# A change to a kernel

A Trainium2 kernel in Tile for eight cores. Each change is traced through the code before it is run; then its result is given, and at the end why.

## The inputs

From the reference program:

~~~python
D_MODEL = 2048
BATCH = 1
SEQ = 256
DEPTH = 2
CHUNK = 64
N_MIXERS = 2
N_HGRN_LAYERS = (DEPTH + 1) // 2
N_GMLP_LAYERS = DEPTH // 2
HGRN_EXPAND = 128
HGRN_HEADS = D_MODEL // HGRN_EXPAND
FORGET_DIM = HGRN_HEADS * HGRN_EXPAND
HGRN_HEAD_V = D_MODEL // HGRN_HEADS
HGRN_IN_WIDTH = 2 * FORGET_DIM + 2 * D_MODEL
GMLP_BLOCK = 128
GMLP_HALF = D_MODEL
GMLP_GROUPS = 16
GMLP_GROUP_DIM = GMLP_HALF // GMLP_GROUPS
D_FF = 4 * D_MODEL
NORM_EPS = 1e-6
kernel_name = "hgrn2_gmlp_interleaved_trunk"
_drawn_inputs = setup_float32
def setup_float32(seed: int = 0) -> dict:
    key = jax.random.key(0)
    ks = jax.random.split(key, 16)
    f32 = jnp.float32
    nrm = lambda k, shape, scale: jax.random.normal(k, shape, f32) * scale
    return {
        "x": nrm(ks[0], (BATCH, SEQ, D_MODEL), 1.0),
        "norm_mix": 1.0 + nrm(ks[1], (DEPTH, D_MODEL), 0.05),
        "norm_mlp": 1.0 + nrm(ks[2], (DEPTH, D_MODEL), 0.05),
        "final_norm": 1.0 + nrm(ks[3], (D_MODEL,), 0.05),
        "hgrn_w_in": nrm(ks[4], (N_HGRN_LAYERS, D_MODEL, HGRN_IN_WIDTH), D_MODEL ** -0.5),
        "hgrn_w_out": nrm(ks[5], (N_HGRN_LAYERS, D_MODEL, D_MODEL), D_MODEL ** -0.5),
        "hgrn_g_norm": 1.0 + nrm(ks[6], (N_HGRN_LAYERS, HGRN_HEAD_V), 0.05),
        "hgrn_lb_logits": nrm(ks[7], (DEPTH + 1, FORGET_DIM), 0.5),
        "gmlp_w_in": nrm(ks[8], (N_GMLP_LAYERS, D_MODEL, 2 * GMLP_HALF), D_MODEL ** -0.5),
        "gmlp_w_out": nrm(ks[9], (N_GMLP_LAYERS, GMLP_HALF, D_MODEL), GMLP_HALF ** -0.5),
        "gmlp_ln_gain": 1.0 + nrm(ks[10], (N_GMLP_LAYERS, GMLP_HALF), 0.05),
        "gmlp_ln_bias": nrm(ks[11], (N_GMLP_LAYERS, GMLP_HALF), 0.02),
        "gmlp_w_spatial": nrm(ks[12], (N_GMLP_LAYERS, GMLP_GROUPS, GMLP_BLOCK, GMLP_BLOCK), GMLP_BLOCK ** -0.5),
        "gmlp_b_spatial": 1.0 + nrm(ks[13], (N_GMLP_LAYERS, GMLP_GROUPS, GMLP_BLOCK), 0.1),
        "mlp_w1": nrm(ks[14], (DEPTH, D_MODEL, D_FF), D_MODEL ** -0.5),
        "mlp_w2": nrm(ks[15], (DEPTH, D_FF, D_MODEL), D_FF ** -0.5),
    }
def setup_float32(seed=0):
    import zlib
    import numpy as np
    out = dict(_drawn_inputs(seed))
    spreads = {}
    factors = {'gmlp_ln_gain': 3.694, 'gmlp_ln_bias': 8.0}
    for name, (base, spread) in spreads.items():
        noise = np.random.default_rng([zlib.crc32(name.encode()), seed]).standard_normal(out[name].shape)
        drawn = base * np.exp(spread * noise) if base else spread * noise
        out[name] = __import__('jax').numpy.asarray(drawn.astype(out[name].dtype))
    for name, factor in factors.items():
        out[name] = (out[name] * factor).astype(out[name].dtype)
    return out
def setup_inputs():
    return {k: jnp.asarray(v).astype(jnp.bfloat16) for k, v in setup_float32(0).items()}
~~~

## The kernel

This version passes the check below. Parts that the changes do not touch are left out, as marked.

~~~python
from concourse import mybir, masks
import concourse.bass as bass
import heapq
ACT = mybir.ActivationFunctionType
OP = mybir.AluOpType
F32 = mybir.dt.float32
BF16 = mybir.dt.bfloat16
I32 = mybir.dt.int32
AX = mybir.AxisListType
EPS = 1e-6
C8 = ("core_a", "core_b", "hbm")
def input_shard_spec():
    return {
        "norm_mlp": (None, C8),
        "final_norm": (C8,),
        "hgrn_w_out": (None, None, C8),
        "hgrn_lb_logits": (None, C8),
        "gmlp_w_out": (None, None, C8),
        "gmlp_ln_gain": (None, C8),
        "gmlp_ln_bias": (None, C8),
        "gmlp_w_spatial": (None, C8, None, None),
        "gmlp_b_spatial": (None, C8, None),
# ... lines 23 to 25 left out
def kernel(tc, ins, outs):
# ... lines 27 to 29 left out
    V, S, P, T = nc.vector, nc.scalar, nc.gpsimd, nc.tensor
    DEP = mybir.DependencyInfo(mybir.DependencyClass.Sync, mybir.DependencyReason.DATA)
# ... lines 32 to 34 left out
    def pump(n=1, gate=None):
        for _ in range(min(n, len(pend))):
            _, out_ap, in_ap, small = pend.pop(0)
            d = nc.sync.dma_start(out=out_ap, in_=in_ap)
            if small:
                continue
            if len(wq) >= st["pace"]:
                tc.add_manual_dep(d.ins, wq[-st["pace"]].ins.name, DEP, reason="pace")
            if gate is not None:
                tc.add_manual_dep(d.ins, gate.ins.name, DEP, reason="gate")
                gate = None
            wq.append(d)
    def need(key):
        while any(e[0] == key for e in pend):
            pump()
    def wdma(out_ap, in_ap, key=None, small=False):
        pend.append((key, out_ap, in_ap, small))
# ... lines 52 to 57 left out
    ):
        def mm():
            return pp.tile([128, 512], F32, name="mm", tag="mm", bufs=5)
        def sm():
            return pp.tile([128, 512], F32, name="sm", tag="sm", bufs=3)
        def smb():
            return pp.tile([128, 1024], BF16, name="smb", tag="sm", bufs=3)
        S.preload_act_table_set("natural_log_exp_and_others")
        rmx = ap.tile([18, 128], BF16, name="rmx")
        S.dma_start(out=rmx[0:16, :], in_=ins["norm_mix"][0, :].rearrange("(k p) -> k p", p=128))
        xf_t = wp.tile([128, 16384], BF16, name="xf", tag="W", bufs=3)
        xf = xf_t[:, 0:4096].rearrange("p (c h f) -> p c h f", c=2, h=2)
        for hf in range(2):
# ... lines 71 to 73 left out
        rows = ap.tile([32, 128], BF16, name="rows")
        R_MLP, R_LB, R_GN, R_LNG = 0, 4, 10, 11
        S.dma_start(out=rows[4:10, :], in_=ins["hgrn_lb_logits"][:, :].rearrange("l (m p) -> (l m) p", p=128))
        S.dma_start(out=rows[0:4, :], in_=ins["norm_mlp"][:, :].rearrange("l (m p) -> (l m) p", p=128))
        S.dma_start(out=rows[10:11, :], in_=ins["hgrn_g_norm"][:, :])
        S.dma_start(out=rows[11:13, :], in_=ins["gmlp_ln_gain"][:, :].rearrange("l (m p) -> (l m) p", p=128))
        w_in = wp.tile([128, 4, 16, 256], BF16, name="w_in", tag="W", bufs=3)
        def load_wo(src, name, ks=range(0, 16, 4), t=None):
            if t is None:
                t = wp.tile([128, 16, 256], BF16, name=name, tag="WO", bufs=2)
            for k in ks:
                wdma(t[:, k:k + 4, :], src[0, 128 * k:128 * (k + 4), :].rearrange("(k p) f -> p k f", p=128), name)
            return t
        def load_w1(l):
            t = wp.tile([128, 16, 1024], BF16, name=f"w1_{l}", tag="W", bufs=3)
            for c in range(0, 1024, 256):
                for k in range(0, 16, 4):
                    wdma(t[:, k:k + 4, c:c + 256],
                         ins["mlp_w1"][l, 128 * k:128 * (k + 4), c:c + 256].rearrange("(k p) f -> p k f", p=128), ("w1", l, c // 256))
            return t
        def load_w2(l):
            t = wp.tile([128, 8, 2048], BF16, name=f"w2_{l}", tag="W", bufs=3)
            for c in range(0, 2048, 256):
                for k in range(0, 8, 4):
                    wdma(t[:, k:k + 4, c:c + 256],
                         ins["mlp_w2"][l, 128 * k:128 * (k + 4), c:c + 256].rearrange("(k p) f -> p k f", p=128), ("w2", l, c // 256))
            return t
        xo = ap.tile([128, 2, 256], BF16, name="xo")
        for qi, qo in enumerate((1, 0, 2, 3)):
            if qi == 2:
                wdma(rmx[16:18, :], ins["norm_mix"][1, bass.ds(pid * 256, 256)].rearrange("(k p) -> k p", p=128), small=True)
                for hf in range(2):
                    wdma(xo[:, hf, :], ins["x"][0, 128 * hf:128 * hf + 128, bass.ds(pid * 256, 256)], small=True)
            for k in range(0, 16, 4):
                wdma(w_in[:, qi, k:k + 4, :],
                     ins["hgrn_w_in"][0, 128 * k:128 * (k + 4), bass.ds(pid * 256 + 2048 * qo, 256)].rearrange("(k p) f -> p k f", p=128))
        pump(99)
        w_out = load_wo(ins["hgrn_w_out"], "w_out")
        wsp = ap.tile([128, 2, 128], BF16, name="wsp")
        wdma(wsp[:], ins["gmlp_w_spatial"][0, :, :, :].rearrange("g t s -> t g s"), small=True)
        brow = ap.tile([1, 2, 128], BF16, name="brow")
        wdma(brow[:], ins["gmlp_b_spatial"][0:1, :, :], small=True)
        lnb = ap.tile([128, 256], BF16, name="lnb")
        wdma(lnb[:], ins["gmlp_ln_bias"][0:1, :].broadcast_to([128, 256]), small=True)
        grow = ap.tile([128, 256], BF16, name="grow")
        wdma(grow[:], ins["final_norm"][:].rearrange("(o f) -> o f", o=1).broadcast_to([128, 256]), small=True)
        w1 = [load_w1(0), None]
        w2 = [load_w2(0), None]
        pump(999)
        identb = ap.tile([128, 128], BF16, name="identb")
        masks.make_identity(nc, identb[:])
        hp_cm = tc.sbuf_pool(name="hg", bufs=1)
        onesb = ap.tile([128, 512], BF16, name="onesb")
        V.memset(onesb[:], 1.0)
        onesf = ap.tile([128, 128], F32, name="onesf")
        V.memset(onesf[:], 1.0)
        epst = ap.tile([128, 1], F32, name="epst")
        V.memset(epst[:], EPS)
        mhalf = ap.tile([128, 1], F32, name="mhalf")
        V.memset(mhalf[:], -0.5)
        mone = ap.tile([128, 1], F32, name="mone")
        V.memset(mone[:], -1.0)
        identf = ap.tile([128, 128], F32, name="identf")
        V.tensor_copy(out=identf[:], in_=identb[:])
        def halves(t):
            return [t[:, 2048 * hf:2048 * hf + 2048].rearrange("p (r f) -> p r f", r=8) for hf in range(2)]
        xs_t = [ap.tile([128, 4096], BF16, name=f"xs{i}") for i in range(3)]
        xs = [halves(t) for t in xs_t]
        xT = xs_t[1][:].rearrange("p (k t) -> p k t", k=16)
        xsm = [ap.tile([128, 8, 2], F32, name=f"xsm{i}") for i in range(11)]
        shared = [t[:] for t in xs_t] + [t[:] for t in xsm]
        with tc.collective(replica_groups=[list(range(8))], shared_outs=shared, sems=40) as cc:
            def ag(dst, src, **how):
                s = cc.sems[st["sem"]]
                st["sem"] += 1
                inc = cc.remote_dma_broadcast_einops(dst, src, remote_sem=s, **(how or {"repeat": "R p f -> S p R f"}))
                cc.wait_inc(s, inc, acquire=[dst])
            def a2a(dst, src):
                ag(dst, src, rearrange="R p S f -> S p R f")
            def small_send(src, n):
                t = xsm[st["sm"]]
                st["sm"] += 1
                ag(t[:, :, 0:n], src)
                return t[:, :, 0:n]
            def small_recv(t, n):
                r = ap.tile([128, n], F32, name="smr", tag="smr", bufs=8)
                V.tensor_reduce(out=r[:], in_=t.rearrange("p r n -> p n r"), axis=AX.X, op=OP.add)
                return r
            def bc_row(col, dst, eng=None):
                dg = ap.tile([128, 128], F32, name="dg", tag="dg", bufs=2)
                V.tensor_scalar(out=dg[:], in0=identf[:], scalar1=col, scalar2=None, op0=OP.mult)
                p_ = sm()
                T.matmul(p_[:, 0:128], lhsT=onesf[:], rhs=dg[:], start=True, stop=True)
                if eng is S:
                    S.activation(out=dst, in_=p_[:, 0:128], func=ACT.Copy)
                else:
                    V.tensor_copy(out=dst, in_=p_[:, 0:128])
            hp = hp_cm.__enter__()
            Et = [hp.tile([128, 2, 8, 128], BF16, name=f"Et{hf}") for hf in range(2)]
            for hf in range(2):
                V.memset(Et[hf][:], 0.0)
            os_ = [ap.tile([128, 256], BF16, name=f"os{hf}") for hf in range(2)]
            sct = [hp.tile([128, 2, 128], BF16, name=f"sct{hf}") for hf in range(2)]
            for hf in range(2):
                P.memset(sct[hf][:], 0.0)
            cmask = ap.tile([128, 2, 128], F32, name="cmask")
# ... lines 180 to 182 left out
            def warm_up(n):
                warm = warm0 if not st["w"] else sm()
                for _ in range(n):
                    T.matmul(warm[:, 0:512], lhsT=onesb[:, 0:128], rhs=onesb[:], start=True, stop=True)
            warm0 = mm()
            warm_up(4)
            prx = smb()
            T.transpose(prx[:, 0:16], rmx[0:16, :], identb[0:16, 0:16])
            pmx = ap.tile([128, 16], F32, name="pmx")
            V.tensor_copy(out=pmx[:], in_=prx[:, 0:16])
            pmx1 = ap.tile([128, 2], F32, name="pmx1")
            def g_mix(l, m):
                return pmx1[:, m:m + 1]
            ssp = ap.tile([128, 2, 2], F32, name="ssp")
            par = ap.tile([128, 13], F32, name="par")
            pr = sm()
            rc0 = ap.tile([128, 2], F32, name="rc0")
            rsb0 = ap.tile([128, 256], F32, name="rsb0")
            lbm = ap.tile([128, 2], F32, name="lbm")
            lbe = ap.tile([128, 3, 2], F32, name="lbe")
            lbs = ap.tile([128, 2], F32, name="lbs")
            lb = ap.tile([128, 2], F32, name="lb")
            oml = ap.tile([128, 2], F32, name="oml")
            SL = [slice(0, 128), slice(128, 256)]
            def rc_chain(hf):
                P.tensor_tensor(out=rc0[:, hf:hf + 1], in0=ssp[:, hf, 0:1], in1=ssp[:, hf, 1:2], op=OP.add)
                S.activation(out=rc0[:, hf:hf + 1], in_=rc0[:, hf:hf + 1], func=ACT.Ln, bias=epst[:], scale=1.0 / 2048)
                S.activation(out=rc0[:, hf:hf + 1], in_=rc0[:, hf:hf + 1], func=ACT.Exp, scale=-0.5)
            def rc_diag(hf):
                dg = ap.tile([128, 128], F32, name="dg", tag="dg", bufs=2)
                V.tensor_scalar(out=dg[:], in0=identf[:], scalar1=rc0[:, hf:hf + 1], scalar2=None, op0=OP.mult)
                return dg
            def rc_row(hf, dg):
                p_ = sm()
                T.matmul(p_[:, 0:128], lhsT=onesf[:], rhs=dg[:], start=True, stop=True)
                S.activation(out=rsb0[:, SL[hf]], in_=p_[:, 0:128], func=ACT.Copy)
            def params():
                lg = [par[:, R_LB + 2 * j:R_LB + 2 * j + 2] for j in range(3)]
                V.tensor_tensor(out=lbm[:], in0=lg[0], in1=lg[1], op=OP.max)
                V.tensor_tensor(out=lbm[:], in0=lbm[:], in1=lg[2], op=OP.max)
                for j in range(3):
                    P.tensor_tensor(out=lbe[:, j, :], in0=lg[j], in1=lbm[:], op=OP.subtract)
                S.activation(out=lbe[:], in_=lbe[:], func=ACT.Exp)
                P.tensor_tensor(out=lbs[:], in0=lbe[:, 0, :], in1=lbe[:, 1, :], op=OP.add)
                P.tensor_tensor(out=lbs[:], in0=lbs[:], in1=lbe[:, 2, :], op=OP.add)
                P.tensor_tensor(out=lbs[:], in0=lbs[:], in1=mone[:].to_broadcast([128, 2]), op=OP.pow)
                P.tensor_tensor(out=lb[:], in0=lbe[:, 0, :], in1=lbs[:], op=OP.mult)
                P.tensor_scalar(out=oml[:], in0=lb[:], scalar1=-1.0, scalar2=1.0, op0=OP.mult, op1=OP.add)
            def turn(n, ch, hf):
                px = smb() if n < 2 else pp.tile([128, 1024], BF16, name="mmb", tag="mm", bufs=5)
                for k in range(8):
                    T.transpose(px[:, 128 * k:128 * k + 128], xf[:, ch, hf, 128 * k:128 * k + 128], identb[:])
                warm_up(1)
                gx = pmx[:, 8 * ch:8 * ch + 8].unsqueeze(2).to_broadcast([128, 8, 128])
                V.tensor_tensor(out=xT[:, 8 * ch:8 * ch + 8, SL[hf]], in0=px[:].rearrange("p (k t) -> p k t", k=8), in1=gx, op=OP.mult)
                junk = ap.tile([128, 1024], BF16, name="junk", tag="junk", bufs=1)
                S.activation(out=junk[:], in_=xf[:, ch, hf, :], func=ACT.Square, accum_out=ssp[:, hf, ch:ch + 1])
# ... lines 240 to 243 left out
            dgs[0] = rc_diag(0)
            T.matmul(pr[:, 0:13], lhsT=rows[0:13, :], rhs=identb[0:13, 0:13], start=True, stop=True)
            S.activation(out=par[:], in_=pr[:, 0:13], func=ACT.Copy)
            turn(2, 0, 1)
            h0 = ap.tile([128, 2, 256], F32, name="h0", tag="h", bufs=3)
            h0g = ap.tile([128, 2, 256], F32, name="h0g", tag="hgp", bufs=1)
            def g_mlp(l, m):
                return par[:, R_MLP + 2 * l + m:R_MLP + 2 * l + m + 1]
            def own_columns():
                px = smb()
                for m in range(2):
                    for hf in range(2):
                        T.transpose(px[:, 256 * m + 128 * hf:256 * m + 128 * hf + 128], xo[:, hf, 128 * m:128 * m + 128], identb[:])
                S.activation(out=h0[:].rearrange("p m t -> p (m t)"), in_=px[:, 0:512], func=ACT.Copy)
                pr = sm()
                T.matmul(pr[:, 0:2], lhsT=rmx[0:18, :], rhs=identb[0:18, 16:18], start=True, stop=True)
                S.activation(out=pmx1[:], in_=pr[:, 0:2], func=ACT.Copy)
            def own_gain():
                for m in range(2):
                    P.tensor_scalar(out=h0g[:, m, :], in0=h0[:, m, :], scalar1=g_mlp(0, m), scalar2=None, op0=OP.mult)
            def ht(name, dt=F32):
                return hp.tile([128, 2, 256], dt, name=name, tag=name, bufs=1)
            def proj(ps, q_, kts, hf, heads):
                for kt in kts:
                    for h in heads:
                        o = ps[h][:, 0:128] if len(ps) == 2 else ps[0][:, 128 * h:128 * h + 128]
                        mmul(o, lhsT=w_in[:, q_, kt, 128 * h:128 * h + 128], rhs=xT[:, kt, SL[hf]], start=(kt == 0), stop=(kt == 15))
            def evac(dst, ps, hf):
                sl = SL[hf]
                if len(ps) == 2:
                    for h in range(2):
                        V.tensor_tensor(out=dst[:, h, sl], in0=ps[h][:, 0:128], in1=rsb0[:, sl], op=OP.mult)
                else:
                    V.tensor_tensor(out=dst[:, :, sl], in0=ps[0][:, 0:256].rearrange("p (h t) -> p h t", h=2),
                                    in1=rsb0[:, sl].unsqueeze(1).to_broadcast([128, 2, 128]), op=OP.mult)
            def mmi(ps, kts, hf):
                for kt in kts:
                    mmul(ps[:, 0:256], lhsT=xT[:, kt, SL[hf]], rhs=w_in[:, 2, kt, :], start=(kt == 0), stop=(kt == 15))
# ... lines 282 to 289 left out
            vt = hp.tile([128, 2, 256], BF16, name="vt")
            kd = hp.tile([128, 2, 128], BF16, name="kd")
            kdt = hp.tile([128, 2, 128], BF16, name="kdt")
            SA = hp.tile([128, 2, 128], BF16, name="SA")
            qi_ = hp.tile([128, 2, 128], BF16, name="qi_")
            def f_evac(hf):
                sl = SL[hf]
                evac(fs, pf[hf], hf)
                V.tensor_scalar(out=fs[:, :, sl], in0=fs[:, :, sl], scalar1=-9.9, scalar2=None, op0=OP.max)
            def f_logs(hf):
                sl = SL[hf]
                S.activation(out=e1[:, :, sl], in_=fs[:, :, sl], func=ACT.Exp, scale=-1.0)
                S.activation(out=L1[:, :, sl], in_=e1[:, :, sl], func=ACT.Ln, bias=1.0)
                P.tensor_tensor(out=u[:, :, sl], in0=fs[:, :, sl], in1=L1[:, :, sl], op=OP.add)
            def f_logs2(hf):
                for h in range(2):
                    S.activation(out=M1[:, h, SL[hf]], in_=e1[:, h, SL[hf]], func=ACT.Ln, bias=1.0, scale=lb[:, h:h + 1])
            def scans(hf):
                for h in range(2):
                    V.tensor_tensor_scan(out=b[:, h, SL[hf]], data0=M1[:, h, SL[hf]], data1=L1[:, h, SL[hf]], initial=0.0, op0=OP.add, op1=OP.subtract)
                (P if hf else V).tensor_tensor(out=bp[:, :, SL[hf]], in0=b[:, :, SL[hf]], in1=u[:, :, SL[hf]], op=OP.add)
            def decay(hf, i2):
                t0 = 128 * hf
                n = 32 * (i2 + 1)
                D = hp.tile([128, 2, 2, 128], F32, name="D", tag="D", bufs=2)
                r = b[:, :, t0 + 32 * i2 + 7:t0 + 32 * i2 + 24:16].unsqueeze(3).to_broadcast([128, 2, 2, n])
                q_ = bp[:, :, t0:t0 + n].unsqueeze(2).to_broadcast([128, 2, 2, n])
                V.tensor_tensor(out=D[:, :, :, 0:n], in0=r, in1=q_, op=OP.subtract)
                return lambda: S.activation(out=Et[hf][:, :, 2 * i2:2 * i2 + 2, 0:n], in_=D[:, :, :, 0:n], func=ACT.Exp)
            def q_evac(hf):
                sl = SL[hf]
                evac(qs, pq[hf], hf)
                V.tensor_scalar(out=qc[:, :, sl], in0=qs[:, :, sl], scalar1=-40.0, scalar2=None, op0=OP.max)
            def q_logs(hf):
                sl = SL[hf]
                S.activation(out=qc[:, :, sl], in_=qc[:, :, sl], func=ACT.Exp, scale=-1.0)
                S.activation(out=Lq[:, :, sl], in_=qc[:, :, sl], func=ACT.Ln, bias=1.0)
            def q_arg1(hf):
                sl = SL[hf]
                V.tensor_tensor(out=A1[:, :, sl], in0=b[:, :, sl], in1=Lq[:, :, sl], op=OP.subtract)
            def q_arg2(hf):
                sl = SL[hf]
                V.tensor_tensor(out=A2[:, :, sl].rearrange("p h (i j) -> p h i j", j=16), in0=A1[:, :, sl].rearrange("p h (i j) -> p h i j", j=16),
                                in1=b[:, :, 128 * hf + 7:128 * hf + 128:16].unsqueeze(3).to_broadcast([128, 2, 8, 16]), op=OP.subtract)
            def q_exp(hf):
                S.activation(out=A2[:, :, SL[hf]], in_=A2[:, :, SL[hf]], func=ACT.Exp)
            def q_tilde(hf):
                sl = SL[hf]
                for h in range(2):
                    V.scalar_tensor_tensor(out=qt[:, h, sl], in0=qs[:, h, sl], scalar=oml[:, h:h + 1], in1=A2[:, h, sl], op0=OP.mult, op1=OP.mult)
            def g_evac(hf):
                sl = SL[hf]
                evac(gs, pg[hf], hf)
                V.tensor_scalar(out=gc[:, :, sl], in0=gs[:, :, sl], scalar1=-40.0, scalar2=None, op0=OP.max)
            def g_logs(hf):
                sl = SL[hf]
                S.activation(out=gc[:, :, sl], in_=gc[:, :, sl], func=ACT.Exp, scale=-1.0)
                S.activation(out=Lg[:, :, sl], in_=gc[:, :, sl], func=ACT.Ln, bias=1.0)
            def scores(hf):
                psc = sm()
                for h in range(2):
                    for i in range(8):
                        T.matmul(psc[:, 128 * h + 16 * i:128 * h + 16 * i + 16], lhsT=Et[hf][:, h, i, :],
                                 rhs=qt[:, h, 128 * hf + 16 * i:128 * hf + 16 * i + 16], start=True, stop=True)
                V.copy_predicated(out=sct[hf][:].rearrange("p h t -> p (h t)"), mask=cmask[:].rearrange("p h t -> p (h t)").bitcast(I32), data=psc[:, 0:256])
            def vout(hf, pv):
                S.activation(out=vt[:, hf, :], in_=pv[:, 0:256], func=ACT.Copy, scale=rc0[:, hf:hf + 1])
            def attend(hf):
                po = sm()
                for h in range(2):
                    T.matmul(po[:, 128 * h:128 * h + 128], lhsT=vt[:, hf, 128 * h:128 * h + 128], rhs=sct[hf][:, h, :], start=True, stop=(hf == 0))
                    if hf == 1:
                        T.matmul(po[:, 128 * h:128 * h + 128], lhsT=SA[:, h, :], rhs=qi_[:, h, :], start=False, stop=True)
                sq = hp.tile([128, 256], BF16, name="sq", tag="sq", bufs=2)
                S.activation(out=sq[:], in_=po[:, 0:256], func=ACT.Square)
                return po, sq
            def norm_log(sq):
                pb = sm()
                T.matmul(pb[:, 0:256], lhsT=onesb[:, 0:128], rhs=sq[:], start=True, stop=True)
                Lo = hp.tile([128, 2, 128], F32, name="Lo", tag="Lo", bufs=1)
                S.activation(out=Lo[:].rearrange("p h t -> p (h t)"), in_=pb[:, 0:256], func=ACT.Ln, bias=epst[:], scale=1.0 / 128)
                return Lo
            def gated(hf, po):
                t1 = hp.tile([128, 2, 128], F32, name="t1", tag="t1", bufs=1)
                V.scalar_tensor_tensor(out=t1[:], in0=po[:, 0:256].rearrange("p (h t) -> p h t", h=2), scalar=par[:, R_GN:R_GN + 1], in1=gs[:, :, SL[hf]], op0=OP.mult, op1=OP.mult)
                return t1
            def norm_exp(hf, Lo):
                V.scalar_tensor_tensor(out=Lo[:], in0=Lo[:], scalar=0.5, in1=Lg[:, :, SL[hf]], op0=OP.mult, op1=OP.add)
                S.activation(out=Lo[:], in_=Lo[:], func=ACT.Exp, scale=-1.0)
            def o_out(hf, t1, Lo):
                V.tensor_tensor(out=os_[hf][:].rearrange("p (h t) -> p h t", h=2), in0=t1[:], in1=Lo[:], op=OP.mult)
                ag(xs[0][hf], os_[hf][:])
            clk = {"t": 0.0, "n": 0}
            heap = []
            class Task:
                def __init__(self, gen, at):
                    self.gen, self.done, self.val = gen, False, None
                    heapq.heappush(heap, (at, clk["n"], self))
                    clk["n"] += 1
            def run_due():
                while heap and heap[0][0] <= clk["t"]:
                    at, _, t = heapq.heappop(heap)
                    try:
                        d = next(t.gen)
                        heapq.heappush(heap, (at + d, clk["n"], t))
                        clk["n"] += 1
                    except StopIteration as e:
                        t.done, t.val = True, e.value
            def spend(us):
                clk["t"] += us
                run_due()
            def spawn(gen, delay=0.0):
                return Task(gen, clk["t"] + delay)
            def join(t):
                while not t.done:
                    clk["t"] = max(clk["t"], heap[0][0])
                    run_due()
                return t.val
            def kslice(t, kt):
                return t[:, kt // 2, 128 * (kt % 2):128 * (kt % 2) + 128]
            def sumsq(h, sl):
                sqt = ap.tile([128, 2, 128], BF16, name="sqt", tag="sqt", bufs=2)
                S.activation(out=sqt[:], in_=h[:, :, sl], func=ACT.Square)
                yield 1.2
                p_ = sm()
                for m in range(2):
                    T.matmul(p_[:, 0:1], lhsT=sqt[:, m, :], rhs=onesb[:, 0:1], start=(m == 0), stop=(m == 1))
                c = ap.tile([128, 1], F32, name="ssc", tag="ssc", bufs=8)
                V.tensor_copy(out=c[:], in_=p_[:, 0:1])
                return small_send(c[:], 1)
            def ms_eps(ss):
                r = ap.tile([128, 1], F32, name="mse", tag="mse", bufs=8)
                V.tensor_scalar(out=r[:], in0=ss, scalar1=1.0 / 2048, scalar2=EPS, op0=OP.mult, op1=OP.add)
                return r
            def rsqrt_col(ss):
                r = ms_eps(ss)
                q = ap.tile([128, 1], F32, name="rsq", tag="rsq", bufs=8)
                P.tensor_tensor(out=q[:], in0=r[:], in1=mhalf[:], op=OP.pow)
                return q
            def out_proj_pe(W, src):
                need("w_out" if W is w_out else "wgo")
                pw = [mm(), mm()]
                for m in range(2):
                    out_proj_part(W, src, pw, m)
                    spend(1.05)
                return pw
            def out_proj_part(W, src, pw, m):
                for kt in range(16):
                    mmul(pw[m][:, 0:128], lhsT=W[:, kt, 128 * m:128 * m + 128], rhs=kslice(src, kt), start=(kt == 0), stop=(kt == 15))
            def out_proj_post(pw, hold, holdg, gain, hf, hnew, dst, after):
                sl = SL[hf]
                hg = ap.tile([128, 256], BF16, name="hg", tag="hg", bufs=4)
# ... lines 442 to 444 left out
                for m in range(2):
                    V.tensor_tensor(out=hnew[:, m, sl], in0=pw[m][:, 0:128], in1=hold[:, m, sl], op=OP.add)
                yield 2.0
                t = yield from sumsq(hnew, sl)
                yield 6.0
                r = ms_eps(small_recv(t, 1)[:])
                V.reciprocal(out=r[:], in_=r[:])
                yield 1.2
                return (yield from after(r, hf))
            def s2_row(r, hf):
                s2 = ap.tile([128, 128], F32, name="s2", tag="s2", bufs=2)
                dg = ap.tile([128, 128], F32, name="dg", tag="dg", bufs=2)
                V.tensor_scalar(out=dg[:], in0=identf[:], scalar1=r[:], scalar2=None, op0=OP.mult)
                for m in range(2):
                    P.tensor_scalar(out=h1g[:, m, SL[hf]], in0=h1[:, m, SL[hf]], scalar1=g_mix(1, m), scalar2=None, op0=OP.mult)
                yield 1.5
                p_ = sm()
                T.matmul(p_[:, 0:128], lhsT=onesf[:], rhs=dg[:], start=True, stop=True)
                S.activation(out=s2[:], in_=p_[:, 0:128], func=ACT.Copy)
                return s2
            def mlp_up(W, src):
                aT = ap2.tile([128, 8, 128], BF16, name="aT", tag="aT", bufs=2)
                def evac(f, n, p_):
                    r = ap2.tile([128, 256], F32, name="rl", tag="rl", bufs=2)
                    S.activation(out=r[:, 0:128 * n], in_=p_[:, 0:128 * n], func=ACT.Relu)
                    V.tensor_tensor(out=aT[:, f:f + n, :].rearrange("p a t -> p (a t)"), in0=r[:, 0:128 * n], in1=r[:, 0:128 * n], op=OP.mult)
                def quarter(c):
                    need(("w1", 0 if W is w1[0] else 1, c))
                    for f in (2 * c, 2 * c + 1):
                        if f % 2 == 0 or f == 7:
                            p_ = mm()
                        o = 128 * (f % 2) if f < 6 else 0
                        for kt in range(16):
                            mmul(p_[:, o:o + 128], lhsT=W[:, kt, 128 * f:128 * f + 128], rhs=kslice(src, kt), start=(kt == 0), stop=(kt == 15))
                        if f >= 6:
                            evac(f, 1, p_)
                        elif f % 2 == 1:
                            evac(f - 1, 2, p_)
                        spend(1.05)
                return aT, quarter
            def mlp_up_all(W, src):
                aT, q = mlp_up(W, src)
                for c in range(4):
                    q(c)
                return aT
            def mlp_down(aT, pt, part):
                W = w2[0]
                for c in range(8):
                    need(("w2", 0, c))
                ptf = pt[:].rearrange("p s f -> p (s f)")
                groups = [((0,), (1,))] + [((2, 3),)] + [(tuple(range(c, c + 4)),) for c in (4, 8)] + [((12, 13),), ((14, 15),)]
                for gi in part:
                    banks = [(cts, mm()) for cts in groups[gi]]
                    n = 0
                    if len(banks) == 2:
                        for k in range(8):
                            for cts, p_ in banks:
                                mmul(p_[:, 0:128], lhsT=W[:, k, 128 * cts[0]:128 * cts[0] + 128], rhs=aT[:, k, :], start=(k == 0), stop=(k == 7))
                        spend(1.05)
                    else:
                        cts, p_ = banks[0]
                        for j, ct in enumerate(cts):
                            for k in range(8):
                                mmul(p_[:, 128 * j:128 * j + 128], lhsT=W[:, k, 128 * ct:128 * ct + 128], rhs=aT[:, k, :], start=(k == 0), stop=(k == 7))
                            if j % 2 == 1:
                                spend(1.05)
                    for bi, (cts, p_) in enumerate(banks):
                        w = 128 * len(cts)
                        o = ptf[:, 128 * cts[0]:128 * cts[0] + w]
                        if (gi + bi) % 2 == 0:
                            S.activation(out=o, in_=p_[:, 0:w], func=ACT.Copy)
                        else:
                            V.tensor_copy(out=o, in_=p_[:, 0:w])
            def new_ptk():
                return ap2.tile([128, 8, 128], BF16, name="ptk", tag="ptk", bufs=2)
            def fin_down(aT, pt, part, s0, n, eng):
                W = w2[1][:].rearrange("p k (s m f) -> p k s m f", s=8, m=2)
                for c in range(s0, s0 + n):
                    need(("w2", 1, c))
                p_ = mm()
                for k in range(8):
                    mmul(p_[:, 0:128 * n], lhsT=aT[:, k, :], rhs=W[:, k, s0:s0 + n, part, :], start=(k == 0), stop=(k == 7))
                    if k == 3 and n == 4:
                        spend(1.05)
                spend(1.05)
                o = pt[:, s0:s0 + n, :].rearrange("p s f -> p (s f)")
                if eng is S:
                    S.activation(out=o, in_=p_[:, 0:128 * n], func=ACT.Copy)
                else:
                    V.tensor_copy(out=o, in_=p_[:, 0:128 * n])
            def rs_sum(rs, s2, on_pe):
                sm_ = ap2.tile([128, 2, 128], F32, name="rsum", tag="rsum", bufs=1)
                s2b = s2[:].unsqueeze(1).to_broadcast([128, 2, 128])
                if on_pe:
                    p_ = sm()
                    for r in range(8):
                        T.matmul(p_[:, 0:256], lhsT=identb[:], rhs=rs[:, r, :], start=(r == 0), stop=(r == 7))
                    V.tensor_tensor(out=sm_[:], in0=p_[:, 0:256].rearrange("p (m t) -> p m t", m=2), in1=s2b, op=OP.mult)
                else:
                    V.tensor_reduce(out=sm_[:].rearrange("p m t -> p (m t)"), in_=rs.rearrange("p r f -> p f r"), axis=AX.X, op=OP.add)
                    V.tensor_tensor(out=sm_[:], in0=sm_[:], in1=s2b, op=OP.mult)
                return sm_
            h1 = ap.tile([128, 2, 256], F32, name="h1", tag="h", bufs=3)
            h1g = ap.tile([128, 2, 256], F32, name="h1g", tag="hgp3", bufs=1)
            tk1 = []
            st["w"] = 1
            A, B = 0, 1
            K16 = range(16)
            pf, pq, pg = [None, None], [None, None], [None, None]
            pf[A] = [mm(), mm()]
            proj(pf[A], 0, range(4), A, (0, 1))
            rc_row(A, dgs[0])
            params()
            turn(3, 1, 1)
            proj(pf[A], 0, range(4, 16), A, (0, 1))
            f_evac(A)
            f_logs(A)
            f_logs2(A)
            rc_chain(1)
            pf[B] = [mm()]
# ... lines 565 to 637 left out
            pw = [mm(), mm()]
            out_proj_part(w_out, xs[0][A], pw, 0)
            out_proj_part(w_out, xs[0][A], pw, 1)
            tk1.append(spawn(out_proj_post(pw, h0, h0g, lambda m: g_mlp(0, m), A, h1, xs[2][A], s2_row)))
            run_due()
            pk = smb()
            for h in range(2):
                T.transpose(pk[:, 128 * h:128 * h + 128], kd[:, h, :], identb[:])
            V.tensor_copy(out=kdt[:].rearrange("p h s -> p (h s)"), in_=pk[:, 0:256])
            V.tensor_tensor(out=qi_[:], in0=qs[:, :, SL[B]], in1=A1[:, :, SL[B]], op=OP.mult)
            g_evac(B)
            scores(B)
            pS = sm()
            for h in range(2):
                T.matmul(pS[:, 128 * h:128 * h + 128], lhsT=kdt[:, h, :], rhs=vt[:, 0, 128 * h:128 * h + 128], start=True, stop=True)
            for h in range(2):
                V.tensor_scalar(out=SA[:, h, :], in0=pS[:, 128 * h:128 * h + 128], scalar1=oml[:, h:h + 1], scalar2=None, op0=OP.mult)
            poB, sqB = attend(B)
            g_logs(B)
            LoB = norm_log(sqB)
            t1B = gated(B, poB)
            norm_exp(B, LoB)
            o_out(B, t1B, LoB)
            S.preload_act_table_set("gelu_and_others")
            hp_cm.__exit__(None, None, None)
            ap2_cm = tc.sbuf_pool(name="ap2", bufs=1)
            ap2 = ap2_cm.__enter__()
            wg = ap2.tile([128, 2, 16, 256], BF16, name="wg")
            for qi, qo in enumerate((1, 0)):
                for k in range(0, 16, 4):
                    wdma(wg[:, qi, k:k + 4, :],
                         ins["gmlp_w_in"][0, 128 * k:128 * (k + 4), bass.ds(pid * 256 + 2048 * qo, 256)].rearrange("(k p) f -> p k f", p=128), ("wg", qi))
            wgo = load_wo(ins["gmlp_w_out"], "wgo")
            w1[1] = load_w1(1)
            w2[1] = load_w2(1)
            st["pace"] = 3
            pump(999)
            h2 = ap.tile([128, 2, 256], F32, name="h2", tag="h", bufs=3)
            h2g = ap.tile([128, 2, 256], F32, name="h2g", tag="hgp", bufs=1)
            def post0(hf, pt):
                sl = SL[hf]
                a2a(xs[1][hf], pt[:])
                yield 3.4
                s2 = join(tk1[hf])
                sm_ = rs_sum(xs[1][hf], s2, hf == 0)
                yield 1.5 if hf == 0 else 2.6
                hg = ap.tile([128, 256], BF16, name="hg", tag="hg", bufs=4)
                for m in range(2):
                    V.scalar_tensor_tensor(out=hg[:, 128 * m:128 * m + 128], in0=sm_[:, m, :], scalar=g_mix(1, m), in1=h1g[:, m, sl], op0=OP.mult, op1=OP.add)
                ag(xs[0][hf], hg[:])
                V.tensor_tensor(out=h2[:, :, sl], in0=sm_[:], in1=h1[:, :, sl], op=OP.add)
                yield 0.5
                t = yield from sumsq(h2, sl)
                for m in range(2):
                    P.tensor_scalar(out=h2g[:, m, sl], in0=h2[:, m, sl], scalar1=g_mlp(1, m), scalar2=None, op0=OP.mult)
                yield 3.0
                return rsqrt_col(small_recv(t, 1)[:])
            def new_pt():
                return ap2.tile([128, 8, 256], BF16, name="pt", tag="pt", bufs=1)
            wsT = ap.tile([128, 2, 128], BF16, name="wsT")
            addT = ap.tile([128, 2, 128], F32, name="addT")
            def gparams():
                pw_ = smb()
                for g in range(2):
                    T.transpose(pw_[:, 128 * g:128 * g + 128], wsp[:, g, :], identb[:])
                V.tensor_copy(out=wsT[:].rearrange("p g t -> p (g t)"), in_=pw_[:, 0:256])
                V.memset(wsT[64:128, :, 0:64], 0.0)
                yield 2.0
                pa = sm()
                for g in range(2):
                    T.matmul(pa[:, 128 * g:128 * g + 128], lhsT=lnb[:, 128 * g:128 * g + 128], rhs=wsT[:, g, :], start=True, stop=False)
                    T.matmul(pa[:, 128 * g:128 * g + 128], lhsT=onesb[0:1, 0:128], rhs=brow[:, g, :], start=False, stop=True)
                V.tensor_copy(out=addT[:].rearrange("p g t -> p (g t)"), in_=pa[:, 0:256])
            gms = [ap.tile([128, 256], BF16, name=f"gms{hf}") for hf in range(2)]
            def gmlp_in(hf, rc):
                src = xs[0][hf]
                need(("wg", 0))
                pv = mm()
                for kt in range(16):
                    mmul(pv[:, 0:256], lhsT=kslice(src, kt), rhs=wg[:, 0, kt, :], start=(kt == 0), stop=(kt == 15))
                    if kt == 7:
                        spend(1.05)
                spend(1.05)
                need(("wg", 1))
                pu = mm()
# ... lines 723 to 725 left out
                for m in range(2):
                    for kt in range(16):
                        mmul(pu[:, 128 * m:128 * m + 128], lhsT=wg[:, 1, kt, 128 * m:128 * m + 128], rhs=kslice(src, kt), start=(kt == 0), stop=(kt == 15))
                    if m == 0:
                        spend(1.05)
                u_ready.append(1)
                spend(1.05)
                return tk
            def gmlp_mix(hf, rc, pv, pu, u_ready):
                zv = ap2.tile([128, 256], F32, name="zv", tag="zv", bufs=2)
                stt = ap.tile([128, 2], F32, name="stt", tag="stt", bufs=2)
                S.activation(out=zv[:], in_=pv[:, 0:256], func=ACT.Gelu, scale=rc[:], accum_out=stt[:, 0:1])
                jk = ap.tile([128, 1024], BF16, name="jk", tag="junk", bufs=1)
                S.activation(out=jk[:, 0:256], in_=zv[:], func=ACT.Square, accum_out=stt[:, 1:2])
                t = small_send(stt[:], 2)
                rb = ap2.tile([128, 128], F32, name="rb", tag="rb", bufs=2)
                dg = ap.tile([128, 128], F32, name="dg", tag="dg", bufs=2)
                V.tensor_scalar(out=dg[:], in0=identf[:], scalar1=rc[:], scalar2=None, op0=OP.mult)
                yield 0.6
                p_ = sm()
                T.matmul(p_[:, 0:128], lhsT=onesf[:], rhs=dg[:], start=True, stop=True)
                V.tensor_copy(out=rb[:], in_=p_[:, 0:128])
                yield 1.5
                sr = small_recv(t, 2)
                mu = ap.tile([128, 2], F32, name="mu", tag="mu", bufs=2)
                V.tensor_scalar(out=mu[:], in0=sr[:], scalar1=1.0 / 2048, scalar2=None, op0=OP.mult)
                nm2 = ap.tile([128, 1], F32, name="nm2", tag="nm2", bufs=2)
                V.scalar_tensor_tensor(out=nm2[:], in0=mu[:, 0:1], scalar=-1.0, in1=mu[:, 0:1], op0=OP.mult, op1=OP.mult)
                va = ap.tile([128, 1], F32, name="va", tag="va", bufs=2)
                V.tensor_tensor(out=va[:], in0=mu[:, 1:2], in1=nm2[:], op=OP.add)
                V.tensor_scalar(out=va[:], in0=va[:], scalar1=0.0, scalar2=EPS, op0=OP.max, op1=OP.add)
                rv = ap.tile([128, 1], F32, name="rv", tag="rv", bufs=2)
                P.tensor_tensor(out=rv[:], in0=va[:], in1=mhalf[:], op=OP.pow)
                while not u_ready:
                    yield 0.5
                ut = ap2.tile([128, 2, 128], F32, name="ut", tag="ut", bufs=1)
                V.tensor_tensor(out=ut[:], in0=pu[:, 0:256].rearrange("p (m t) -> p m t", m=2), in1=rb[:].unsqueeze(1).to_broadcast([128, 2, 128]), op=OP.mult)
                S.activation(out=ut[:], in_=ut[:], func=ACT.Gelu)
                vn = ap2.tile([128, 256], BF16, name="vn", tag="vn", bufs=2)
                V.tensor_scalar(out=vn[:], in0=zv[:], scalar1=mu[:, 0:1], scalar2=rv[:], op0=OP.subtract, op1=OP.mult)
                yield 1.6
                pm = sm()
                for g in range(2):
                    T.matmul(pm[:, 128 * g:128 * g + 128], lhsT=vn[:, 128 * g:128 * g + 128], rhs=wsT[:, g, :], start=True, stop=True)
                mx = ap2.tile([128, 2, 128], F32, name="mx", tag="mx", bufs=1)
                for g in range(2):
                    V.scalar_tensor_tensor(out=mx[:, g, :], in0=pm[:, 128 * g:128 * g + 128], scalar=par[:, R_LNG + g:R_LNG + g + 1], in1=addT[:, g, :], op0=OP.mult, op1=OP.add)
                V.tensor_tensor(out=gms[hf][:].rearrange("p (g t) -> p g t", g=2), in0=mx[:], in1=ut[:], op=OP.mult)
                ag(xs[1][hf], gms[hf][:])
                yield 3.0
            h3 = ap.tile([128, 2, 256], F32, name="h3", tag="h", bufs=3)
            h3t = ap.tile([128, 2, 256], F32, name="h3t", tag="hgp2", bufs=1)
            tk3 = [None, None]
            def tok_major(r, hf):
                p_ = sm()
                for m in range(2):
                    T.transpose(p_[:, 128 * m:128 * m + 128], h3[:, m, SL[hf]], identf[:])
                S.activation(out=h3t[:, hf, :], in_=p_[:, 0:256], func=ACT.Copy)
                return r
                yield
            def gout(hf):
                pw = out_proj_pe(wgo, xs[1][hf])
                tk3[hf] = spawn(out_proj_post(pw, h2, h2g, lambda m: g_mlp(1, m), hf, h3, xs[2][hf], tok_major))
                run_due()
            def dpart(i, hf, p):
                o = 2048 * hf + 1024 * p
                return xs_t[i][:, o:o + 1024].rearrange("p (r f) -> p r f", r=8)
            def post1(hf, pt, p, ssf):
                rs = dpart(0, hf, p)
                a2a(rs, pt[:])
                yield 2.6
                r = join(tk3[hf])
                if hf == 1:
                    acc = sm()[:, 0:128]
                    for k in range(8):
                        T.matmul(acc, lhsT=identb[:], rhs=rs[:, k, :], start=(k == 0), stop=(k == 7))
                else:
                    acc_t = ap2.tile([128, 128], F32, name="acc", tag="acc", bufs=1)
                    acc = acc_t[:]
                    V.tensor_reduce(out=acc, in_=rs.rearrange("p r f -> p f r"), axis=AX.X, op=OP.add)
                    yield 1.2
                h4 = ap2.tile([128, 128], F32, name="h4", tag="h4", bufs=1)
                V.scalar_tensor_tensor(out=h4[:], in0=acc, scalar=r[:], in1=h3t[:, hf, 128 * p:128 * p + 128], op0=OP.mult, op1=OP.add)
                fo = ap2.tile([128, 128], BF16, name="fo", tag="fo", bufs=2)
                V.tensor_tensor(out=fo[:], in0=h4[:], in1=grow[:, 128 * p:128 * p + 128], op=OP.mult)
                jk = ap.tile([128, 1024], BF16, name="jk", tag="junk", bufs=1)
                S.activation(out=jk[:, 0:128], in_=h4[:], func=ACT.Square, accum_out=ssf[:, p:p + 1])
                t = small_send(ssf[:], 2) if p == 1 else None
                ag(dpart(1, hf, p), fo[:])
                return t
            def store(hf, t):
                sr = ap.tile([128, 1], F32, name="fss", tag="fss", bufs=2)
                V.tensor_reduce(out=sr[:], in_=t.rearrange("p r n -> p (r n)"), axis=AX.X, op=OP.add)
                rc = rsqrt_col(sr[:])
                yield 2.0
                ot = ap2.tile([128, 8, 2, 128], BF16, name="ot", tag="pt", bufs=1)
                for r0 in (0, 4):
                    for p in range(2):
                        src = dpart(1, hf, p)[:, r0:r0 + 4, :]
                        if (r0, p) == (4, 0):
                            S.activation(out=ot[:, r0:r0 + 4, p, :], in_=src, func=ACT.Copy, scale=rc[:])
                        else:
                            V.tensor_scalar(out=ot[:, r0:r0 + 4, p, :], in0=src, scalar1=rc[:], scalar2=None, op0=OP.mult)
                    (S if r0 else nc.sync).dma_start(out=out[0, 128 * hf:128 * hf + 128, 256 * r0:256 * r0 + 1024], in_=ot[:, r0:r0 + 4, :, :].rearrange("p r m f -> p (r m f)"))
            ssf = [ap.tile([128, 2], F32, name=f"ssf{hf}") for hf in range(2)]
            aA, qA = mlp_up(w1[0], xs[2][0])
            qA(0)
            qA(1)
            pw = out_proj_pe(w_out, xs[0][1])
            tk1.append(spawn(out_proj_post(pw, h0, h0g, lambda m: g_mlp(0, m), 1, h1, xs[2][1], s2_row)))
            run_due()
            qA(2)
            qA(3)
            spawn(gparams())
            pA = new_pt()
            mlp_down(aA, pA, range(6))
            aB, qB = mlp_up(w1[0], xs[2][1])
            k0A = spawn(post0(0, pA))
            run_due()
            qB(0)
            qB(1)
            qB(2)
            qB(3)
            pB = new_pt()
            kgA = gmlp_in(0, join(k0A))
            mlp_down(aB, pB, range(4))
            join(kgA)
            gout(0)
            mlp_down(aB, pB, (4, 5))
            k0B = spawn(post0(1, pB))
            run_due()
            aA = mlp_up_all(w1[1], xs[2][0])
            kgB = gmlp_in(1, join(k0B))
            p0, p1 = new_ptk(), new_ptk()
            fin_down(aA, p0, 0, 0, 4, S)
            fin_down(aA, p1, 1, 0, 4, V)
            join(kgB)
            gout(1)
            fin_down(aA, p0, 0, 4, 4, S)
            k1 = spawn(post1(0, p0, 0, ssf[0]))
            run_due()
            fin_down(aA, p1, 1, 4, 4, V)
            k2 = spawn(post1(0, p1, 1, ssf[0]))
            run_due()
            aB = mlp_up_all(w1[1], xs[2][1])
            join(k1)
            kS = spawn(store(0, join(k2)))
            p0, p1 = new_ptk(), new_ptk()
            fin_down(aB, p0, 0, 0, 4, S)
            fin_down(aB, p0, 0, 4, 4, V)
            k1 = spawn(post1(1, p0, 0, ssf[1]))
            run_due()
            fin_down(aB, p1, 1, 0, 4, S)
            fin_down(aB, p1, 1, 4, 2, S)
            fin_down(aB, p1, 1, 6, 2, V)
            join(kS)
            k2 = spawn(post1(1, p1, 1, ssf[1]))
            join(k1)
            join(spawn(store(1, join(k2))))
            ap2_cm.__exit__(None, None, None)
~~~

## The check

Each version is built for the chip and then run in the instruction-level simulator with its race detector on. The run must end, and the outputs must be finite and agree with the reference within bounds. A version can fail by a data race, a semaphore race, a deadlock, NaN or inf, wrong values, a read of memory that it has not written, or a refusal by the build. The simulator fills memory that was never written with NaN and refuses most reads of bytes that still belong to an earlier tile. Tile gives a tile its slot at its first write; tiles of one tag take their slots in the order in which the code first writes them, while other ready work may be reordered; a deadlock over slots is found when the kernel is built.

## Change 1, to the kernel above

~~~diff
--- before.py
+++ after.py
@@ -109,6 +109,8 @@
                      ins["hgrn_w_in"][0, 128 * k:128 * (k + 4), bass.ds(pid * 256 + 2048 * qo, 256)].rearrange("(k p) f -> p k f", p=128))
         pump(99)
         w_out = load_wo(ins["hgrn_w_out"], "w_out")
+        w1 = [load_w1(0), None]
+        w2 = [load_w2(0), None]
         wsp = ap.tile([128, 2, 128], BF16, name="wsp")
         wdma(wsp[:], ins["gmlp_w_spatial"][0, :, :, :].rearrange("g t s -> t g s"), small=True)
         brow = ap.tile([1, 2, 128], BF16, name="brow")
@@ -117,8 +119,6 @@
         wdma(lnb[:], ins["gmlp_ln_bias"][0:1, :].broadcast_to([128, 256]), small=True)
         grow = ap.tile([128, 256], BF16, name="grow")
         wdma(grow[:], ins["final_norm"][:].rearrange("(o f) -> o f", o=1).broadcast_to([128, 256]), small=True)
-        w1 = [load_w1(0), None]
-        w2 = [load_w2(0), None]
         pump(999)
         identb = ap.tile([128, 128], BF16, name="identb")
         masks.make_identity(nc, identb[:])
@@ -492,7 +492,7 @@
                 for c in range(8):
                     need(("w2", 0, c))
                 ptf = pt[:].rearrange("p s f -> p (s f)")
-                groups = [((0,), (1,))] + [((2, 3),)] + [(tuple(range(c, c + 4)),) for c in (4, 8)] + [((12, 13),), ((14, 15),)]
+                groups = [((0,), (1,))] + [((2, 3),)] + [((4, 5, 6, 7),)] + [((c, c + 1),) for c in (8, 10, 12, 14)]
                 for gi in part:
                     banks = [(cts, mm()) for cts in groups[gi]]
                     n = 0
@@ -524,9 +524,9 @@
                 p_ = mm()
                 for k in range(8):
                     mmul(p_[:, 0:128 * n], lhsT=aT[:, k, :], rhs=W[:, k, s0:s0 + n, part, :], start=(k == 0), stop=(k == 7))
-                    if k == 3 and n == 4:
-                        spend(1.05)
-                spend(1.05)
+                    if k == 3 and n >= 3:
+                        spend(0.26 * n)
+                spend(0.26 * n if n >= 3 else 0.53 * n)
                 o = pt[:, s0:s0 + n, :].rearrange("p s f -> p (s f)")
                 if eng is S:
                     S.activation(out=o, in_=p_[:, 0:128 * n], func=ACT.Copy)
@@ -677,10 +677,10 @@
             def post0(hf, pt):
                 sl = SL[hf]
                 a2a(xs[1][hf], pt[:])
-                yield 3.4
+                yield 3.4 if hf else 3.1
                 s2 = join(tk1[hf])
-                sm_ = rs_sum(xs[1][hf], s2, hf == 0)
-                yield 1.5 if hf == 0 else 2.6
+                sm_ = rs_sum(xs[1][hf], s2, True)
+                yield 1.5
                 hg = ap.tile([128, 256], BF16, name="hg", tag="hg", bufs=4)
                 for m in range(2):
                     V.scalar_tensor_tensor(out=hg[:, 128 * m:128 * m + 128], in0=sm_[:, m, :], scalar=g_mix(1, m), in1=h1g[:, m, sl], op0=OP.mult, op1=OP.add)
@@ -838,7 +838,7 @@
             qA(3)
             spawn(gparams())
             pA = new_pt()
-            mlp_down(aA, pA, range(6))
+            mlp_down(aA, pA, range(7))
             aB, qB = mlp_up(w1[0], xs[2][1])
             k0A = spawn(post0(0, pA))
             run_due()
@@ -851,7 +851,7 @@
             mlp_down(aB, pB, range(4))
             join(kgA)
             gout(0)
-            mlp_down(aB, pB, (4, 5))
+            mlp_down(aB, pB, (4, 5, 6))
             k0B = spawn(post0(1, pB))
             run_due()
             aA = mlp_up_all(w1[1], xs[2][0])
@@ -859,12 +859,14 @@
             p0, p1 = new_ptk(), new_ptk()
             fin_down(aA, p0, 0, 0, 4, S)
             fin_down(aA, p1, 1, 0, 4, V)
+            fin_down(aA, p0, 0, 4, 3, S)
             join(kgB)
             gout(1)
-            fin_down(aA, p0, 0, 4, 4, S)
+            fin_down(aA, p1, 1, 4, 3, V)
+            fin_down(aA, p0, 0, 7, 1, S)
             k1 = spawn(post1(0, p0, 0, ssf[0]))
             run_due()
-            fin_down(aA, p1, 1, 4, 4, V)
+            fin_down(aA, p1, 1, 7, 1, V)
             k2 = spawn(post1(0, p1, 1, ssf[0]))
             run_due()
             aB = mlp_up_all(w1[1], xs[2][1])
~~~

### Trace

1. Hunks in order.
 - Loads: `load_w1(0)` and `load_w2(0)` move ahead of the `wsp`, `brow`, `lnb`, `grow` loads. This touches the `pend` order, the sync DMA queue and tag `W` (3 slots).
 - `mlp_down`: `groups` goes from six entries to seven. This touches tag `mm` (5 banks) and `pt`.
 - `fin_down`: the virtual times given to `spend` change.
 - `post0`: `yield` times change, and `rs_sum` takes the PE path for both halves. This touches tag `sm` (3 banks).
 - Calls: `range(7)` and `(4, 5, 6)` for the new groups.
 - Final A down: pieces of 4, 4 and 3 stripes before `join(kgB)`, then 3, 1 and 1. This touches `mm`, `ptk`, and the spawn times of `k1` and `k2`.

2. Load order. `pend` now holds `w_out` (4 entries), `w1_0` (16), `w2_0` (16), then four small ones. Tag `W` is first written as `xf`, `w_in`, `w1_0`, `w2_0`, the same order as before, so `w2_0` is the fourth tile and needs the slot of `xf`. Could the small loads, now behind `w2_0` on the sync queue, hold up what frees `xf`? The readers of `xf` are in `turn`: `T.transpose(... xf ..., identb[:])` and the `ACT.Square`. They need `xf`, `identb`, `pmx` and scratch. `pmx` comes from `rmx[0:16, :]`, loaded on `S`. The entries for `rmx[16:18]` and `xo` went out in the earlier `pump(99)`. None of the four small tiles feeds `turn`, so no cycle.

3. Readers of the small tiles: `gparams` reads `wsp`, `lnb`, `brow`; `post1` reads `grow`. All four are written under the same names by `pump(999)`, before those reads are traced. The pace edge skips small entries (`if small: continue`), so `wq` has the same sequence of weight DMAs and `wq[-st["pace"]]` names the same predecessors.

4. The second `W` round: `w1_1` takes the slot after `w_in`, `w2_1` the one after `w1_0`. These tiles are queued later, behind the small loads. The `w1_0` readers need nothing from `w2_1`. Closed.

5. Groups by hand: 0 = `((0,),(1,))`, 1 = `((2,3),)`, 2 = `((4,5,6,7),)`, 3 = `((8,9),)`, 4 = `((10,11),)`, 5 = `((12,13),)`, 6 = `((14,15),)`. Indices 0 to 6 cover columns 0 to 15 once. A runs `range(7)`. B runs `range(4)` for 0 to 9, then `(4, 5, 6)` for 10 to 15. Is any stripe of `pB` unwritten at `a2a`? No: `post0(1, pB)` is spawned after group 6.
 - In a two-column group, column j=1 issues `start=True` after j=0 has finished its eight matmuls. The Trainium skill's PSUM page says such a start clears written-bits and not data, so finished column 0 keeps its sum.

6. `mm` slots around B: `gmlp_in(0)` takes `pv` and `pu`, and groups 0 to 3 take 2+1+1+1 = 5 tiles. The later of these wait for `pv` and `pu` to be released by `gmlp_mix`. Does `gmlp_mix` need a later `mm` tile? Its printed lines take only `sm()` tiles, plus remote data from its own `small_send`. No cycle. Then `gout(0)` takes two and the last groups three, each freed by its own evacuation. Lines of `gmlp_in` and `out_proj_post` are left out, and nothing is assumed of them.

7. Final A. `p0`: stripes 0-3, 4-6, 7. `p1`: 0-3, 4-6, 7. Each is complete before its `post1` is spawned. The width for n=3 is 384 fp32 columns, and for n=1 it is 128, both within a 512-column bank. The rhs `W[:, k, s0:s0+n, part, :]` for s0=7, n=1 ends at stripe 8 of 8, within bounds. `aA` is read by the last pieces before `mlp_up_all` traces the next `aT`, and `aT` has two slots.
 - `mm`: `pv`, `pu` and three pieces make exactly five. `gout(1)` then takes two and waits for `pv` and `pu`, whose readers are already traced by `join(kgB)` and do not depend on `gout(1)`. Closed.

8. PE path for half 1. `T.matmul(p_[:, 0:256], lhsT=identb[:], rhs=rs[:, r, :], ...)` sums eight bf16 blocks in fp32, and V then multiplies by `s2b`. It has one PSUM tensor input and an SBUF output. `rs` is `xs[1][1]`, received under `acquire=[dst]`. The new `sm()` tile is written and read in one step with no `yield` between, so its release needs nothing traced later. `rsum` has one slot, and half 0 has finished with it by `join(k0A)`.

9. New task times. Let `k1` spawn at t0. Its steps fall at t0, t0+2.6 and, after `yield 1.2`, t0+3.8. The next `fin_down` has n=1 and spends 0.53, so `k2` has steps at t0+0.53, t0+3.13, t0+4.33. Before the change the gap was 2.1, so `k2` reached its reduction at t0+4.7, after `k1` had ended. Now `k2` traces `V.tensor_reduce(out=acc, ...)` while `acc` of `k1` is unread, and tag `acc` has `bufs=1`.

10. Does that deadlock? The second `acc` waits for release of the first, whose reader is `V.scalar_tensor_tensor(out=h4[:], in0=acc, scalar=r[:], ...)`, traced later on the same engine. It needs the first `acc`, `r`, `h3t` and the `h4` slot. `r` and `h3t` come from `tk3[0]`; `h4` has no earlier holder. None depends on the second `acc`. The reader is therefore ready work that the scheduler may place before the blocked reduction, and the first-write order of the two `acc` tiles is kept. The wait is not circular.

11. Can `k2` send `ssf` before `k1` fills column 0? `small_send(ssf[:], 2)` is traced at t0+4.33; `accum_out=ssf[:, 0:1]` of `k1` at t0+3.8. The order holds provided neither is stuck in `join(tk3[0])`. The printed yields of that task are 2.0+1.2+6.0+1.2 = 10.4 from `gout(0)`. Three groups give 3.15 and `mlp_up_all` gives 8.4, so 11.55 has gone by, with more in `gmlp_in(1)`. For half 1, `tk3[1]` has 1.56+0.53+0.53+8.4 = 11.02 before `aB` is finished, then further `fin_down` time. Both are done.

12. Shared buffers and semaphores: the number of `ag`, `a2a` and `small_send` calls is unchanged, and each takes the next entry of `cc.sems`. `dpart(0, 0, p)` overwrites `xs[0][0]` after `gmlp_in(0)`; `dpart(1, 0, p)` overwrites `xs[1][0]` after `gout(0)`. Offsets 0 and 1024 do not overlap.

13. Forecast. No certain fault was found. The riskiest new access is the second write to single-slot `acc` while the first is unread. It closes on the `h4` line of step 10, whose inputs all precede the blocked write. What remains is a possible slot deadlock, should the builder fail to move that reader ahead. A pass is expected.

Verdict before the run: it passes the check (chance of passing: 83 in 100).

### Result

The version deadlocked.

~~~text
concourse.bass_interp.DeadlockException: Deadlock detected!
Tile acc_2179 (needed by I-2180, InstTensorReduce from kernel.py::805) is waiting for a slot of tag 'acc' (without tag= or offset=, a tile's tag is its name) of pool 'ap2' (bufs=1); all of that tag's slots are held by acc_2160.
If the tiles on a line above must be live at the same time, raise bufs= for their tag or give some of them another tag.
Core 0, ins I-2199, InstTensorTensor from kernel.py::470 deadlocked waiting for instruction I-2180, InstTensorReduce from kernel.py::805 to start in instruction I-2199
Core 0, ins I-2201, InstTensorScalarPtr from kernel.py::808 deadlocked waiting for instruction I-2199, InstTensorTensor from kernel.py::470 to start in instruction I-2201
Core 0, ins I-2203, InstTensorTensor from kernel.py::810 deadlocked waiting for instruction I-2201, InstTensorScalarPtr from kernel.py::808 to complete in instruction I-2203
Core 0, ins I-2205, InstActivation from kernel.py::812 deadlocked waiting for instruction I-2201, InstTensorScalarPtr from kernel.py::808 to complete in instruction I-2205
Core 0, ins I-2206, InstRemoteDMABroadcastHostgenTriggerAnt from kernel.py::149 deadlocked waiting for instruction I-2203, InstTensorTensor from kernel.py::810 to complete in instruction I-2206
Core 0, ins I-2207, InstRemoteWaitInc from kernel.py::150 deadlocked waiting for instruction I-2206, InstRemoteDMABroadcastHostgenTriggerAnt from kernel.py::149 to complete in instruction I-2207
Core 0, ins I-2209, InstTensorScalarPtr from kernel.py::808 deadlocked waiting for instruction I-2180, InstTensorReduce from kernel.py::805 to complete in instruction I-2209
Core 0, ins I-2209, InstTensorScalarPtr from kernel.py::808 deadlocked waiting for instruction I-2201, InstTensorScalarPtr from kernel.py::808 to start in instruction I-2209
[cut]
~~~

## Trying a fix

The message says `acc_2179`, wanted by I-2180 at line 805, waits for the single slot held by `acc_2160`. Its reader I-2201, line 808, waits for I-2199 to start. I-2199 is the `aT` multiply of `mlp_up`, and it waits for I-2180 to start. All are Vector instructions kept in traced order. With k1 spawned at t0, its reduction falls at t0+2.6 and its reader at t0+3.8. Change 1's one-stripe `fin_down` spends 0.53, so k2 reduces at t0+3.13, between them. Step 9 found that overlap; step 10's reordering does not happen. The message's tail is cut. A repair can trace the reader before the next reduction. Dropping `yield 1.2` does so at any spawn gap; a second `acc` slot would take 512 more bytes per partition.

~~~diff
--- before.py
+++ after.py
@@ -804,5 +804,4 @@
                     acc = acc_t[:]
                     V.tensor_reduce(out=acc, in_=rs.rearrange("p r f -> p f r"), axis=AX.X, op=OP.add)
-                    yield 1.2
                 h4 = ap2.tile([128, 128], F32, name="h4", tag="h4", bufs=1)
                 V.scalar_tensor_tensor(out=h4[:], in0=acc, scalar=r[:], in1=h3t[:, hf, 128 * p:128 * p + 128], op0=OP.mult, op1=OP.add)
~~~

Each half-0 `acc` is now written and read in one step, so no other task can trace a Vector instruction between them. The order k1 at t0+2.6, k2 at t0+3.13 still fills `ssf` column 0 before the send. No tile, byte or semaphore is added. The broadcast of `fo` for part 0 is traced 1.2 sooner but keeps its data dependences. The remaining risk is a fault that this deadlock hid, in the new groups or the split pieces. Chance of passing: 85 in 100.

The patched version passed the check.

The run confirms that tracing the `h4` line in the step of its reduction cures the fault; all of change 1 stays. It was not run on a chip. It gives up the 1.2 in which other tasks' Vector work could be traced between them. The forecast's "traced 1.2 sooner" is false: the clock stops at 2.63 and 4.73, so 2.1 sooner. `rsum` is also held over a `yield`, but `join(k0A)` keeps its two users apart.

## Why change 1 failed

The deciding rule is the same-engine start order that the message shows, together with `bufs=1` in the code: where the instructions of an engine are kept in traced order, an instruction stuck on a slot holds the later ones of its engine. The clock stops at 2.63, 3.68 and 4.73 trace first reduction, second reduction, first reader. In the kernel before the change `k1` reduced at 3.15 and read at 4.2, and `k2` reduced at 5.25, so the 2.1 gap protected the slot.

On a chip. The build stops while the instructions are being ordered, so no program exists and nothing reaches a chip.

The trace in hindsight. Step 10 went wrong. Step 9 had found the second reduction traced while the first `acc` was unread; step 10 then called the reader "ready work that the scheduler may place before the blocked reduction". It took permission to reorder other ready work as a guarantee that a later instruction passes one of its own engine that is stuck on a slot.

The printed code gave the warning: `bufs=1`, a `yield 1.2` between the write and the read of `acc`, and a spawn gap of 0.53, shorter than that yield. Step 10 also overlooked the evacuation that `mlp_up_all` traces on the same engine between the two.

Step 13 repeats the error, although it names the slot deadlock as possible. The due times in step 9 and the sums in step 11 recount correctly. The patched version needs no such reordering.

To carry over. When a change moves the spawn or step times of two tasks that share a one-slot tag, list the trace order of write, yield and read; if the second write is traced before the first tile's reader on the same engine, do not count on the scheduler to move that reader ahead.
